# A change to a kernel

A Trainium2 kernel in raw Bass for eight cores. Each change is traced through the code before it is run; then its result is given, and at the end why.

## The inputs

From the reference program:

~~~python
D_MODEL = 1024
BATCH = 1
SEQ = 128
DEPTH = 1
DEC_BATCH = 1
DEC_SEQ = 1024
PAST_LEN = 128
GRID_W = 64
N_ATT_HEADS = 8
ATT_HEAD_DIM = 64
ATT_WIDTH = N_ATT_HEADS * ATT_HEAD_DIM
WIN_ROWS = 8
WIN_COLS = 16
N_ML_HEADS = 4
ML_HEAD_DIM = 128
ML_WIDTH = N_ML_HEADS * ML_HEAD_DIM
MIX_WIDTH = ATT_WIDTH + ML_WIDTH
N_GATES = 4 * N_ML_HEADS
PROJ_WIDTH = 3 * ATT_WIDTH + 4 * ML_WIDTH + N_GATES
ML_CHUNK = 64
D_FF = 2816
CONV_WIDTH = 3
ROPE_THETA = 10000.0
Q_BLOCK = 128
EPS = 1e-6
kernel_name = 'hybrid_natten_mlstm_prefix_dit_step'
_drawn_inputs = setup_inputs
def setup_inputs(seed: int = 0) -> dict:
    key = jax.random.key(seed)
    ks = jax.random.split(key, 26)
    f32 = jnp.float32
    def nrm(k, shape, s=1.0):
        return jax.random.normal(k, shape, f32) * s
    L = DEPTH
    i_bias = nrm(ks[0], (L, 2, 1, N_ML_HEADS), 0.1)
    f_bias = jnp.linspace(3.0, 6.0, N_ML_HEADS, dtype=f32) + nrm(ks[1], (L, 2, 1, N_ML_HEADS), 0.1)
    b_gate = jnp.concatenate([i_bias, f_bias], axis=2).reshape(L, N_GATES)
    return {
        'x_prompt': nrm(ks[2], (BATCH, SEQ, D_MODEL)),
        'x_sample': nrm(ks[3], (DEC_BATCH, DEC_SEQ, D_MODEL)),
        'cache_k': nrm(ks[4], (DEC_BATCH, L, PAST_LEN, N_ATT_HEADS, ATT_HEAD_DIM)),
        'cache_v': nrm(ks[5], (DEC_BATCH, L, PAST_LEN, N_ATT_HEADS, ATT_HEAD_DIM)),
        'state_C': nrm(ks[6], (DEC_BATCH, L, 2, N_ML_HEADS, ML_HEAD_DIM, ML_HEAD_DIM), 0.1),
        'state_n': nrm(ks[7], (DEC_BATCH, L, 2, N_ML_HEADS, ML_HEAD_DIM), 0.1),
        'state_m': nrm(ks[8], (DEC_BATCH, L, 2, N_ML_HEADS), 0.5),
        'c': nrm(ks[9], (DEC_BATCH, D_MODEL)),
        'c_ctx': nrm(ks[10], (D_MODEL,)),
        'w_mod': nrm(ks[11], (L, D_MODEL, 6 * D_MODEL), 0.5 * D_MODEL ** -0.5),
        'b_mod': nrm(ks[12], (L, 6 * D_MODEL), 0.02),
        'norm1_g': 1.0 + nrm(ks[13], (L, D_MODEL), 0.02),
        'norm2_g': 1.0 + nrm(ks[14], (L, D_MODEL), 0.02),
        'w_in': nrm(ks[15], (L, D_MODEL, PROJ_WIDTH), D_MODEL ** -0.5),
        'b_gate': b_gate,
        'q_norm_g': 1.0 + nrm(ks[16], (L, ATT_HEAD_DIM), 0.02),
        'k_norm_g': 1.0 + nrm(ks[17], (L, ATT_HEAD_DIM), 0.02),
        'rpb': nrm(ks[18], (L, N_ATT_HEADS, 2 * WIN_ROWS - 1, 2 * WIN_COLS - 1), 0.1),
        'ml_norm_g': 1.0 + nrm(ks[19], (L, ML_WIDTH), 0.02),
        'w_out': nrm(ks[20], (L, MIX_WIDTH, D_MODEL), MIX_WIDTH ** -0.5),
        'w_up': nrm(ks[21], (L, D_MODEL, 2 * D_FF), D_MODEL ** -0.5),
        'conv_w': nrm(ks[22], (L, CONV_WIDTH, 2 * D_FF), CONV_WIDTH ** -0.5),
        'conv_b': nrm(ks[23], (L, 2 * D_FF), 0.02),
        'w_down': nrm(ks[24], (L, D_FF, D_MODEL), D_FF ** -0.5),
    }
def setup_inputs(seed=0):
    import zlib
    import numpy as np
    out = dict(_drawn_inputs(seed))
    spreads = {}
    factors = {'cache_k': 4.542,
     'cache_v': 3.4,
     'state_C': 8.0,
     'state_n': 8.0,
     'state_m': 8.0,
     'norm2_g': 8.0,
     'q_norm_g': 8.0,
     'k_norm_g': 8.203,
     'rpb': 49.611,
     'ml_norm_g': 25.117,
     'conv_b': 8.0}
    for name, (base, spread) in spreads.items():
        noise = np.random.default_rng([zlib.crc32(name.encode()), seed]).standard_normal(out[name].shape)
        drawn = base * np.exp(spread * noise) if base else spread * noise
        out[name] = __import__('jax').numpy.asarray(drawn.astype(out[name].dtype))
    for name, factor in factors.items():
        out[name] = (out[name] * factor).astype(out[name].dtype)
    return out
~~~

## The kernel

This version passes the check below. Parts that the changes do not touch are left out, as marked.

~~~python
from contextlib import ExitStack
import concourse.bass as bass
from concourse import mybir
F32 = mybir.dt.float32
F32R = mybir.dt.float32r
ALU = mybir.AluOpType
ACT = mybir.ActivationFunctionType
AX = mybir.AxisListType
CORES = 8
P = 128
D = 1024
KT = D // P
# ... lines 13 to 27 left out
BLK = 512
# ... lines 29 to 50 left out
S, S_MIX, S_END = 10, 10, 14
R, R_END, R_START = 12, 26, 12
WHOLE = (KT - 2, KT - 1)
def stream_order():
    out, at = [], [0]
    def mod(*blocks):
        out.extend(("m", b, k) for k in range(KT) for b in blocks)
# ... lines 58 to 87 left out
    slot, before, last = [], [], {}
# ... lines 89 to 227 left out
def keep_busy(pe, out, ones, n):
    for j in range(n):
        pe.matmul(out, ones, ones, start=True, stop=True)
# ... lines 231 to 237 left out
MATS = {}
# ... lines 239 to 241 left out
def project(nc, io, keep, w, right):
    with ExitStack() as ctx, ExitStack() as far:
# ... lines 244 to 257 left out
        keep["kT"] = kT = right.enter_context(nc.sbuf_tensor("keysT", [P, HP, KEYS], F32, side="right"))
        keep["v_at"] = v_at = right.enter_context(nc.sbuf_tensor("values", [P, AT, AW], F32, side="right"))
# ... lines 260 to 289 left out
        spare = ps("pj_spare", BLK)
# ... lines 291 to 309 left out
        mod_read = sem("pj_mod_read")
# ... lines 311 to 324 left out
        kv_done = sem("pj_kv_done")
        kv_read = sem("pj_kv_read")
        k_rope = sem("pj_k_rope")
        own_read = sem("pj_own_read")
        own_sum = sem("pj_own_sum")
        swap_done = sem("pj_swap_done")
        ak_done = sem("pj_ak_done")
        ak_squared = sem("pj_ak_squared")
        ak_summed = sem("pj_ak_summed")
        ak_rstd = sem("pj_ak_rstd")
        ak_scaled = sem("pj_ak_scaled")
        ak_turned = sem("pj_ak_turned")
        ak_read = sem("pj_ak_read")
        rms_in = sem("pj_rms_in")
        rms_sum = sem("pj_rms_sum")
        rms_rstd = sem("pj_rms_rstd")
        av_done = sem("pj_av_done")
        av_read = sem("pj_av_read")
        context_in = sem("pj_context_in")
        vec_link = sem("pj_vec_link")
        act_link = sem("pj_act_link")
        pool_link = sem("pj_pool_link")
        block = ctx.enter_context(nc.Block())
        SMALL = 16 * 6
        KV_BANKS = 5
        ones, ident = keep["ones"], mats[:, MATS["ident"]]
        def near_or_far(k, t):
            if t < NT:
                return [h_near[:, k, part, t * P:(t + 1) * P] for part in range(2)]
            return [h_far[:, k, part, t * P - NEAR:(t + 1) * P - NEAR] for part in range(2)]
        @block.sync
        def _(sp):
            def load_x(j, tokens, done):
                sp.dma_start(xT[:, 2 * j:2 * j + 2, tokens], io["xT"][:, 2 * j:2 * j + 2, tokens]).then_inc(done[j], 16)
            for j in range(4):
                load_x(j, slice(0, NEAR), near_in)
            w.load(sp, PLACE["m", 4, 0])
            for j in range(4):
                load_x(j, slice(NEAR, TOK), far_in)
            w.load(sp, PLACE["m", 10, 0] + R)
        @block.gpsimd
        def _(pool):
            link = Links(pool, pool_link)
            w.pool(pool, range(GATE_N + KT))
            pool.wait_ge(w.released, IN_AT[MK] + KT)
            pool.dma_start(kT[:, :, NEAR:], io["cache_kT"]).then_inc(context_in, 16)
            pool.dma_start(v_at[:, NT, :], io["cache_v"]).then_inc(context_in, 16)
            for t in range(NT):
                pool.wait_ge(ak_summed, t + 1)
                link.wait(pool.tensor_scalar(ak_sum[:, t, :], ak_sum[:, t, :], 1.0 / AD, EPS, ALU.mult, ALU.add))
                pool.tensor_tensor(ak_sum[:, t, :], ak_sum[:, t, :], half[:, :], ALU.pow).then_inc(ak_rstd, 1)
            pool.wait_ge(context_in, 32)
        def wait_kv(eng, b, t):
            if t == TT - 1:
                eng.wait_ge(w.released, IN_AT[b] + KT)
            else:
                eng.wait_ge(kv_done, (TT - 1) * (b - MV) + t + 1)
        def mod_out(blocks):
            at = slice(4 * blocks[0], 4 * blocks[-1] + 4)
            return (spare if blocks[0] < 8 else two)[:, at], at
        def mod_row_bank(b):
            return unit[0][0:1, :]
        def kv_bank(n):
            return (unit[0][:, :], unit[1][:, :], unit[2][:, :], two[:, 0:BLK], two[:, BLK:])[n % KV_BANKS]
        def own_banks(b):
            a = [rows[:, 0:BLK], rows[:, BLK:], unit[0][:, :], spare[:, :]] if b == MO else [two[:, 0:BLK], two[:, BLK:], unit[1][:, :], unit[2][:, :]]
            return [x[:, 0:2 * OWN] for x in a]
        def rms_cuts():
            n = 2 * OWN
            return [(slice(0, n), unit[0][:, 0:n]), (slice(n, 2 * n), spare[:, 0:n])]
        def token_bank(t):
            return (rows[:, 0:BLK], rows[:, BLK:], two[:, BLK:])[t % 3]
        def wait_tile(eng, b, t, done):
            if t == NT - 1:
                eng.wait_ge(w.released, IN_AT[b] + KT)
            else:
                eng.wait_ge(done, t + 1)
        @block.tensor
        def _(pe):
            def mod_slices(b, ks):
# ... lines 405 to 413 stand in the diff
                    if b not in MOD_ON_TENSOR:
                        pe.wait_ge(w.mod_used, (mod_turn(b) + 1) * KT)
                    row = b in MOD_ON_TENSOR
                    for j in range(4):
                        at = slice(j * P, (j + 1) * P)
                        part = mod_row_at[:, at] if row else acc[mod_turn(b) % 2][:, at]
                        mm = pe.matmul(mod_out((b,))[0][:, j:j + 1], part, ones[0:1 if row else P, 0:1], start=True, stop=True)
                    mm.then_inc(cols_done, 1)
            pe.wait_ge(ones_set, 1)
            pe.wait_ge(silu_c, 1)
            for j in range(KT // 2):
                pe.wait_ge(added, j + 1)
                for at in (slice(0, BLK), slice(BLK, NEAR)):
                    mm = pe.matmul(two[:, at], ones[:, :], sq_sum[j % 2][:, at], start=(j == 0), stop=(j == KT // 2 - 1))
                mm.then_inc(summed, 1)
            mod_slices(1, range(KT))
            mod_columns(0, 1)
            def gate_product(out, tokens, k, h, first, last):
                i = k // 4
                at = slice(k % 4 * P, k % 4 * P + P)
                return three(pe, out, w.parts(i, at), (h[:, k, 0, tokens], h[:, k, 1, tokens]), first, last)
            def gates_near(ks):
                for k in ks:
                    if k % 4 == 0:
                        w.wait_low(pe, k // 4)
                    pe.wait_ge(h_lo_near, k + 1)
                    gate_product(rows[:, 0:BLK], slice(0, BLK), k, h_near, k == 0, k == KT - 1)
                    gate_product(rows[:, BLK:NEAR], slice(BLK, NEAR), k, h_near, k == 0, False)
            def gates_far():
                for k in range(KT):
                    pe.wait_ge(h_lo_far, k + 1)
                    mm = gate_product(rows[:, NEAR:TOK], slice(0, FAR), k, h_far, False, k == KT - 1)
                    if k % 4 == 3:
                        mm.then_inc(w.released, 1)
            def sum_far():
                pe.wait_ge(far_added, KT - 1)
                pe.wait_ge(mod_read, 4)
                pe.matmul(spare[:, P:P + FAR], ones[:, :], far_sum, start=True, stop=True).then_inc(far_summed, 1)
            def token_tile(b, t, bank, last, ks=range(KT)):
                for k in ks:
                    if t == 0:
                        w.wait_low(pe, IN_AT[b] + k)
                    mm = three(pe, bank, near_or_far(k, t), w.parts(IN_AT[b] + k), k == 0, k == KT - 1)
                    if last:
                        mm.then_inc(w.released, 1)
                return mm
            def kv_block(b, first=0, between=lambda t: None):
                for t in range(first, TT):
                    n = TT * (b - MV) + t
                    if n >= KV_BANKS:
                        pe.wait_ge(kv_read, n - KV_BANKS + 1)
                    mm = token_tile(b, t, kv_bank(n), t == TT - 1)
                    if t < TT - 1:
                        mm.then_inc(kv_done, 1)
                    between(t)
            def own_block(b):
                for k in range(KT):
                    w.wait_low(pe, IN_AT[b] + k)
                    for c, bank in enumerate(own_banks(b)):
                        at = slice(c * P, c * P + P)
                        mm = pair(pe, bank, w.parts(IN_AT[b] + k, at), h_near[:, k, :, 0:OWN], k == 0, k == KT - 1)
                    mm.then_inc(w.released, 1)
            def rms_sums():
                pe.wait_ge(rms_in, 1)
                for at, bank in rms_cuts():
                    mm = pe.matmul(bank, mats[:, MATS["pairs"]], rms_sq[:, at], start=True, stop=True)
                mm.then_inc(rms_sum, 1)
            def ak_turn(t):
                pe.wait_ge(ak_scaled, t + 1)
                if t >= 2:
                    pe.wait_ge(ak_read, t - 1)
                for hp in range(HP):
                    mm = pe.transpose(unit[1 + t % 2][:, hp * P:(hp + 1) * P], ak_norm[t % 2][:, hp * P:(hp + 1) * P], ident)
                mm.then_inc(ak_turned, 1)
# ... lines 488 to 499 stand in the diff
                    mm = token_tile(MV, t, kv_bank(t), False, [k])
                    if k == KT - 1:
                        mm.then_inc(kv_done, 1)
                if k == KT // 2 + 1:
                    sum_far()
                gates_near([k])
            gates_far()
            kv_block(MV, KV_BANKS)
            def turn_weights():
                pe.wait_ge(weigh, 1)
                pe.wait_ge(own_rows, 1)
                for t in range(1, TT):
                    pe.transpose(rows[:, (t - 1) * RW:t * RW], run[:, t * P:(t + 1) * P], ident[0:RW, 0:RW])
                for t in range(2):
                    mm = pe.transpose(rows[:, (TT - 1 + t) * RW:(TT + t) * RW], nat[:, 0, t * P:(t + 1) * P], ident[0:RW, 0:RW])
                mm.then_inc(turned, 1)
            def beside_keys(t):
                for b, at in ((4, 1), (5, 4), (6, 5), (7, TT - 1)):
                    if t == at:
                        mod_columns(b)
                if t == 3:
                    turn_weights()
            kv_block(MK, 0, beside_keys)
            pe.wait_ge(kv_read, 2 * TT - 1)
            own_block(MQ)
            pe.wait_ge(kv_read, 2 * TT)
            pe.wait_ge(turned_read, 1)
            pe.wait_ge(mod_read, 8)
            own_block(MO)
            pe.wait_ge(own_sum, 4)
            own_block(AQ)
            pe.wait_ge(own_sum, 8)
            def wait_bank(n):
                if n == 2:
                    pe.wait_ge(own_sum, 12)
                elif n >= 3:
                    pe.wait_ge(*((ak_scaled, n - 2) if n - 3 < NT else (av_read, n - 2 - NT)))
            for t in range(NT):
                wait_bank(t)
                mm = token_tile(AK, t, token_bank(t), t == NT - 1)
                if t < NT - 1:
                    mm.then_inc(ak_done, 1)
                if t == 0:
                    for at, bank in rms_cuts():
                        mm = pe.matmul(bank, mats[:, MATS["swap"]], keep["q_ml"][:, :, :].rearrange("p h n -> p (h n)")[:, at], start=True, stop=True)
                    mm.then_inc(swap_done, 1)
                if t == 2:
                    rms_sums()
                if t >= 2:
                    ak_turn(t - 2)
            for t in range(NT):
                wait_bank(NT + t)
                mm = token_tile(AV, t, token_bank(NT + t), t == NT - 1)
                if t < NT - 1:
                    mm.then_inc(av_done, 1)
                if t < 2:
                    ak_turn(NT - 2 + t)
                if t == 1:
                    mod_columns(8)
                if t == NT - 1:
                    mod_columns(9)
        @block.scalar
        def _(act):
            link = Links(act, act_link)
            act.dma_start(cols[:, :], io["cols"]).then_inc(cols_in, 16)
            act.wait_ge(cols_in, 16)
            act.activation(csilu[:, :], cols[:, COLS["c"]], ACT.Silu).then_inc(silu_c, 1)
            for k in range(KT):
                act.wait_ge(near_in[k // 2], 16)
                if k >= 2:
                    act.wait_ge(added, k // 2)
                act.activation(sq[k % 2], xT[:, k, 0:NEAR], ACT.Square).then_inc(squared, 1)
            act.wait_ge(summed, KT // 2)
            link.wait(act.activation(rstd[:, 0:NEAR], two[:, 0:NEAR], ACT.Ln, scale=1.0 / D, bias=keep["eps"][:, 0:1]))
            act.activation(rstd[:, 0:NEAR], rstd[:, 0:NEAR], ACT.Exp, scale=-0.5).then_inc(rstd_done, 1)
            act.wait_ge(w.mod_taken, KT)
            act.activation(mod_row_at, mod_row_bank(1), ACT.Copy).then_inc(mod_row, 1)
            def set_h(k, tokens, hi, hi_done, done):
                at = dict(scale=gain[:, k:k + 1], bias=modc[:, mod_at(SH1, k):mod_at(SH1, k) + 1])
                act.activation(hi[:, k, 0, :], xT[:, k, tokens], ACT.Identity, **at).then_inc(hi_done, 1)
# ... lines 580 to 611 left out
            link.wait(act.activation(rstd[:, NEAR:], spare[:, P:P + FAR], ACT.Ln, scale=1.0 / D, bias=keep["eps"][:, 0:1]))
# ... lines 613 to 698 left out
        def _(dve):
# ... lines 700 to 702 left out
            dve.memset(ones[:, :], 1.0).then_inc(ones_set, 1)
# ... lines 704 to 723 left out
            def mod_take(*blocks):
                dve.wait_ge(cols_done, blocks[-1] + 1)
                bank, at = mod_out(blocks)
                dve.tensor_tensor(modc[:, at], bank, cols[:, COLS["b_mod"]][:, at], ALU.add).then_inc(mod_read, len(blocks))
# ... lines 728 to 743 left out
            def gain_of(part):
                mod_take(2 * part, 2 * part + 1)
                dve.wait_ge(mod_read, 2 * part + 2)
# ... lines 747 to 912 left out
def mix(nc, io, keep, w):
    with ExitStack() as ctx:
# ... lines 915 to 918 left out
        cols, mats, ones, pick = keep["cols"], keep["mats"], keep["ones"], keep["pick"]
# ... lines 920 to 963 left out
        both = sem("mx_both")
# ... lines 965 to 1026 left out
        def _(pe):
# ... lines 1028 to 1044 left out
            def read_out(n):
# ... lines 1046 to 1052 left out
                for part, (v, c) in enumerate((([v_ml[:, t, h, 0:MD] for t in range(2)], state[:, r, h, 0:MD]), ([ones[:, :]] * 2, n_rep[n % 2][:, :]))):
# ... lines 1054 to 1098 left out
            def head_sums(c):
# ... lines 1100 to 1102 left out
                pe.matmul(one[3][:, 0:2 * OWN], ones[:, :], hsq[:, 2 * c:2 * c + 2, :].rearrange("p h n -> p (h n)"), start=True, stop=True).then_inc(h_sum, 1)
# ... lines 1104 to 1117 left out
            for n in range(UNITS + 3):
# ... lines 1119 to 1124 left out
                if n >= UNITS:
                    keep_busy(pe, big[0][:, 0:P], ones[:, :], 4)
# ... lines 1127 to 1130 left out
            keep_busy(pe, big[0][:, 0:P], ones[:, :], 10)
        @block.scalar
        def _(act):
# ... lines 1134 to 1142 left out
            def spread_n(n):
# ... lines 1144 to 1146 left out
                act.activation(n_rep[n % 2][:, :], ones[:, :], ACT.Identity, scale=state[:, n % 2, n // 2, MD:HD]).then_inc(n_done, 1)
# ... lines 1148 to 1290 left out
def finish(nc, io, keep, w):
    with w.more, ExitStack() as ctx:
# ... lines 1293 to 1366 left out
        def _(pe):
# ... lines 1368 to 1392 left out
            for k in range(KT):
                pe.wait_ge(squared, k + 1)
                mm = pe.matmul(banks[0][:, 0, 0:OWN], keep["ones"][:, :], sq[:, k, :], start=(k == 0), stop=(k == KT - 1))
            mm.then_inc(summed, 1)
            for j in range(KT):
                mm = pe.matmul(banks[1][:, 0, j:j + 1], keep["mod_acc"][j // 4][:, j % 4 * P:(j % 4 + 1) * P], keep["ones"][:, 0:1], start=True, stop=True)
            mm.then_inc(g2_out, 1)
            keep_busy(pe, banks[1][:, 1, 0:P], keep["ones"][:, :], 9)
# ... lines 1401 to 1489 left out
        def _(dve):
# ... lines 1491 to 1501 left out
            def gated_by_columns(out, acc, gate, done, x, cols_done, end, beside=lambda k: None):
                for c in range(4):
                    dve.wait_ge(*((cols_done, c + 1) if c < 3 else (w.released, end)))
                    gated(out, [4 + c], acc, gate, done, x)
                    beside(4 + c)
# ... lines 1507 to 1594 left out
    before, after = np.arange(a - 1, -1, -1), np.arange(e, LAT)
    nb, na = a - lo, hi - e
    return np.concatenate([np.arange(a, e), before[:nb], after[:na], before[nb:], after[na:]])
def core_constants(core):
# ... lines 1599 to 1601 left out
    cos, sin = np.ones((TOK, 2, 32), f), np.zeros((TOK, 2, 32), f)
# ... lines 1603 to 1622 left out
    pairs = np.kron(np.eye(2, dtype=f), np.ones((AD, AD), f))
# ... lines 1624 to 1685 left out
    for core in range(CORES):
# ... lines 1687 to 1702 left out
def program(nc, io):
    with ExitStack() as ctx, ExitStack() as right:
        keep = {}
        def keeping(name, shape, dt=F32, to=ctx):
            keep[name] = to.enter_context(nc.sbuf_tensor("keep_" + name, shape, dt))
        w = Weights(nc, ctx, io)
        keeping("cols", [P, N_COLS])
        keeping("ones", [P, P])
# ... lines 1711 to 1751 left out
~~~

## The check

Each version is built for the chip and then run in the instruction-level simulator with its race detector on. The run must end, and the outputs must be finite and agree with the reference within bounds. A version can fail by a data race, a semaphore race, a deadlock, NaN or inf, wrong values, a read of memory that it has not written, or a refusal by the build. The simulator fills memory that was never written with NaN and refuses most reads of bytes that still belong to an earlier tile.

## Change 1, to the kernel above

~~~diff
--- before.py
+++ after.py
@@ -405,9 +405,9 @@
                 for k in ks:
                     raw = w.wait_raw(pe, ("m", b, k))
                     pe.matmul(mod_row_bank(b), csilu[:, k:k + 1], raw, start=(k == 0), stop=(k == KT - 1)).then_inc(w.mod_taken, 1)
-            def mod_columns(*blocks):
+            def mod_columns(*blocks, beside=0):
                 if blocks[0]:
-                    pe.wait_ge(mod_read, blocks[0])
+                    pe.wait_ge(mod_read, blocks[0] - beside)
                 if blocks[-1] in MOD_ON_TENSOR:
                     pe.wait_ge(mod_row, mod_turn(blocks[-1]) + 1)
                 for b in blocks:
@@ -488,12 +488,16 @@
             first, rest = range(KT // 2), range(KT // 2, KT)
             for k in first:
                 pe.wait_ge(h_lo_near, k + 1)
+                if k == KT // 2 - 1:
+                    mod_columns(2)
                 for t in range(KV_BANKS):
                     token_tile(MV, t, kv_bank(t), False, [k])
                 if k < 2:
                     gates_near([k])
-            mod_columns(2, 3)
-            gates_near([2, 3])
+            gates_near([2])
+            mod_columns(3, beside=1)
+            gates_near([3])
+            keep_busy(pe, spare[:, P:2 * P], ones[:, :], 12)
             for k in rest:
                 pe.wait_ge(h_lo_near, k + 1)
                 for t in range(KV_BANKS):
~~~

### Trace

1. The diff, hunk by hunk.
 - `mod_columns` gains `beside=0`, so its wait becomes `mod_read >= blocks[0] - beside`.
 - `mod_columns(2)` moves into the `first` loop at k = 3, ahead of that trip's token tiles; it writes `spare[:, 8:12]` and raises `cols_done`.
 - `gates_near([2, 3])` is split, with `mod_columns(3, beside=1)` between the halves, writing `spare[:, 12:16]`.
 - `keep_busy(pe, spare[:, P:2 * P], ones[:, :], 12)` is new: twelve matmuls into `spare[:, 128:256]`.

2. Counts of `cols_done`. `mm.then_inc(cols_done, 1)` sits inside `for b in blocks`, so one call with (2, 3) and two calls both add 2. After `mod_columns(0, 1)` the value is 2, after block 2 it is 3, after block 3 it is 4. The DVE waits `cols_done >= blocks[-1] + 1`, and its totals are unchanged.

3. Does `mod_columns(3, beside=1)` deadlock or pass too early? `gain_of(1)` calls `mod_take(2, 3)`, which waits for 4 and then raises `mod_read` by 2, from 2 to 4. A wait for 3 before block 3 would never end with that pairing; with `beside=1` it is `mod_read >= 2`, already true for block 2. Block 3's writes to columns 12:16 therefore need not follow a read of block 2, and the paired reader cannot begin before `cols_done` is 4. No collision arises between block 3's matmuls and that reader.

4. Can the earlier `mod_columns(2)` hang? It waits `mod_read >= 2` and, as a block outside the tensor path, `mod_used >= (mod_turn(2) + 1) * KT`. Between the new and old positions the tensor queue holds only tiles for k = 3, which have neither `last` nor the k = KT - 1 increment, so nothing is released or signalled there. The old `mod_columns(2, 3)` waited for block 3's accumulation as well, with the same earlier signals. Moving the first wait up withholds no increment from another engine. The definitions of `MOD_ON_TENSOR` and `mod_turn` are left out; the only `mod_slices` call printed is for block 1. This step closes.

5. Gates. `gates_near([2])` then `gates_near([3])` keep the order k = 2, 3 and start only at k = 0, so `rows` still accumulates in sequence. The column matmuls go to `spare`, which is absent from `kv_bank` and from the gate banks; `start=True` there clears no bits of an open group.

6. The operands of `keep_busy`. Both are `ones`, [128, 128], set under `ones_set` before the queue's first matmul. The output is 128 fp32 columns, bytes 512 to 1023 of the `spare` bank, which is `BLK` = 512 columns wide, or 2 KiB. The shape is legal. The later `sum_far` write to `spare[:, P:P + FAR]` follows in the tensor queue, and nothing reads the filler in between.

7. Who else touches that bank at that moment? Block 3's last matmul takes `cols_done` to 4, which frees the DVE for `dve.tensor_tensor(modc[:, at], bank, ...)` with `bank` = `spare[:, 8:16]`. The tensor queue goes on with `gates_near([3])`: its waits are `h_lo_near >= 4`, met at the loop trip, and at most `w.wait_low`, which is called only when k % 4 == 0, so not for k = 3. Then `keep_busy` issues; its body is `pe.matmul(out, ones, ones, ...)` with no wait.

8. Does any line put the DVE read before these twelve writes? The next `mod_read` wait on this queue is `pe.wait_ge(mod_read, 4)` in `sum_far`, called at k = KT // 2 + 1 = 5, after the filler. The last one before it is `mod_read >= 2`. The wait for `h_lo_near >= 5`, which could follow the gain of the second half, is also after the filler. So the read of columns 8:16 and the writes of columns 128:256 are unordered.

9. Do disjoint columns save it? The Trainium skill's page on PSUM says that a TensorE write and a VectorE read in the same bank and quadrant collide even at disjoint columns, so guarding must be by bank. Both accesses cover all 128 partitions. In the other direction nothing holds the DVE either: it needs only `cols_done >= 4`, met before the filler. `gates_near([3])` gives the DVE some time, but duration is not an ordering.

10. Weighing. The counts, the moved wait and the gate order hold. The fault is the filler in the `spare` bank beside `mod_take(2, 3)`, an unordered bank conflict present in every schedule's dependencies, though actual overlap depends on when the DVE arrives. No deadlock or wrong count precedes it. The forecast is a data race on the `spare` bank.

Verdict before the run: it fails with a data race (chance of passing: 27 in 100).

### Result

The version failed with a data race.

~~~text
PsumBankConflict: PSUM bank conflict (core 0): DVE READ(pj_spare) and the earlier PE WRITE(pj_spare) both use PSUM bank 7, partitions 0-31, and nothing orders them: the earlier instruction is PE instruction #123 and engine DVE is only synchronized with PE instructions through #110.
Prior Instruction I-454 :  PE Matmult out=[dt.float32@pj_spare_set+128:[[512, 128], [1, 128]]] in=[dt.float32@keep_ones_set:[[128, 128], [1, 128]], dt.float32@keep_ones_set:[[128, 128], [1, 128]]] start_tensor_calc=True stop_tensor_calc=True tile_size=(128, 128) tile_position=(0, 0) 
Current Instruction I-1976 : DVE TensorTensor out=[dt.float32@keep_mod_set+8:[[48, 128], [1, 8]]] in=[dt.float32@pj_spare_set+8:[[512, 128], [1, 8]], dt.float32@keep_cols_set+16:[[258, 128], [1, 8]]] op=AluOpType.add  update:S[pj_mod_read]+=2
~~~

## Trying a fix

Steps 7 to 9 found this fault. The earlier PE Matmult I-454, PE instruction #123, is the `keep_busy` write at `pj_spare` +128; the current DVE TensorTensor I-1976 reads +8, eight columns, in bank 7. DVE is synchronized only through #110. The repair must order that read before the filler.

~~~diff
--- before.py
+++ after.py
@@ -498,4 +498,5 @@
             mod_columns(3, beside=1)
             gates_near([3])
+            pe.wait_ge(mod_read, 4)
             keep_busy(pe, spare[:, P:2 * P], ones[:, :], 12)
             for k in rest:
~~~

I-1976 itself raises `mod_read` from 2 to 4, so the new wait puts all twelve writes after its read. That read needs only `cols_done >= 4`, raised before the wait, so no cycle appears. The next raise of `mod_read` needs block 4's columns, issued later on the tensor queue; `sum_far` already uses the same count. The risk is a left-out DVE line before `gain_of(1)` that needs later tensor work, which the wait for `h_lo_near >= 5` makes unlikely, or a fault hidden so far. Chance of passing: 88 in 100.

The patched version passed the check.

The run confirms that `pe.wait_ge(mod_read, 4)` orders the filler after the read and ends without a deadlock in the simulator; the patched version was not run on a chip. The patch cures the fault and keeps every hunk of the change. It gives up fillers issued before that read completes. That no left-out DVE line blocks `gain_of(1)` was a guess, which the pass bears out.

## Why change 1 failed

The rule that decides the case is in the Trainium skill's page on PSUM: two engines in one bank and quadrant must be ordered, even at disjoint columns. Before the change, the next write into this bank, in `sum_far`, stood behind `pe.wait_ge(mod_read, 4)`. The page says that such accesses, when they overlap, raise `PSUM_COLLISION` and mostly give the reader wrong data, so a chip would be harmed then.

The trace in hindsight. The forecast was right, and by the real cause. Steps 7 to 9 decided it, and they hold.

Step 3's pairing of blocks 2 and 3 rested on a call of `gain_of` that is left out; the message's eight columns from +8 and the increment of 2 confirm it. Step 4's "a block outside the tensor path" rested on the left-out `MOD_ON_TENSOR`. The patched version passed with the moved columns and `beside=1` in place, so they do not hang in the simulator.

To carry over. When filler matmuls are added into a free part of a PSUM bank, check that waits order them, one way or the other, against every read and write by another engine in the same bank and quadrant, since disjoint columns do not separate them.
